# A change to a kernel

A Trainium2 kernel in Tile. Each change is traced through the code before it is run; then its result is given, and at the end why.

## The inputs

From the reference program:

~~~python
D_MODEL = 1024
BATCH = 1
SEQ = 128
DEPTH = 1
DEC_BATCH = 1
DEC_SEQ = 2048
PAST_LEN = 128
GRID_W = 64
D_MIX = D_MODEL
A_W = D_MIX // 4
B_W = D_MIX // 4
B_GROUPS = 4
B_HD = B_W // B_GROUPS
CHUNK = 128
C_W = D_MIX // 2
C_HEADS = 8
C_HD = C_W // C_HEADS
WIN_ROWS = 8
WIN_COLS = 16
Q_BLOCK = WIN_COLS
K_BLOCK = 2 * WIN_COLS
N_COL_BLOCKS = GRID_W // Q_BLOCK
CONV_K = 3
ALPHA = (2 * DEPTH) ** 0.25
BETA = (8 * DEPTH) ** -0.25
ATTN_SCALE = C_HD ** -0.5
NEG_INF = -1e30
_BRANCH_WIDTHS = (A_W, A_W, A_W, A_W, B_W, B_W, B_W, C_W, C_W, C_W, C_W)
IN_W = sum(_BRANCH_WIDTHS)
SPLIT_POINTS = tuple(sum(_BRANCH_WIDTHS[:i + 1]) for i in range(len(_BRANCH_WIDTHS) - 1))
kernel_name = "hybrid_dit_conv_gmlp_natten_step"
_first_inputs = setup_inputs
_narrow_inputs = setup_inputs
~~~

The reference program's inputs, by name, type and shape:

~~~text
x_prompt: float32 [1, 128, 1024]
x_sample: float32 [1, 2048, 1024]
cache_k: float32 [1, 1, 128, 8, 64]
cache_v: float32 [1, 1, 128, 8, 64]
c: float32 [1, 1024]
c_ctx: float32 [1024]
w_ada: float32 [1, 1024, 3072]
b_ada: float32 [1, 3072]
w_in: float32 [1, 1024, 3840]
conv_w: float32 [1, 3, 256]
gmlp_ln_g: float32 [1, 256]
gmlp_ln_b: float32 [1, 256]
w_spatial: float32 [1, 4, 128, 128]
b_spatial: float32 [1, 4, 128]
rpb: float32 [1, 8, 15, 31]
w_out: float32 [1, 1024, 1024]
ln_g: float32 [1, 1024]
ln_b: float32 [1, 1024]
~~~

## The kernel

This version passes the check below. Parts that the changes do not touch are left out, as marked.

~~~python
import heapq
from contextlib import ExitStack
# ... lines 3 to 9 stand in the diff
F32 = mybir.dt.float32
F32R = mybir.dt.float32r
F16 = mybir.dt.float16
BF16 = mybir.dt.bfloat16
I32 = mybir.dt.int32
AF = mybir.ActivationFunctionType
ALU = mybir.AluOpType
AX = mybir.AxisListType
PSUM = bass.MemoryType.PSUM
DRAM = bass.MemoryType.DRAM
P = 128
D = 1024
KB = 8
# ... lines 23 to 26 left out
HEADS = 8
# ... lines 28 to 30 left out
XA, BA, CA, GA, U0, V0, GB = 0, 256, 512, 768, 1024, 1280, 1536
Q0, K0, VV0, GC = 1792, 2304, 2816, 3328
PJ = 3
WA_BUFS = 8
T = dict(
# ... lines 36 to 61 left out
    x0=16,
    wv=14,
    rnd=(1, 2, 3, 4, 5, 6, 7, 8, 10, 11, 13),
    h16=1,
    n16=5,
    h0=18,
# ... lines 68 to 80 stand in the diff
    a_start=(7400.0, 6000.0, 5650.0, 6200.0),
    a_val=(5700.0, 7500.0, 6200.0, 5600.0),
    a_step=(700.0, 700.0, 2100.0, 2750.0, 3700.0),
    out_open=1000.0,
    a_guard=2,
    av_guard=3,
# ... lines 87 to 108 left out
def window_masks():
    import ml_dtypes
    m = np.full((P, MASK_N), -1e30, np.float32)
    for rb, rk in ((0, 0), (1, 1), (3, 2)):
        for j, jk in ((0, 0), (1, 1), (3, 2)):
            for q in range(P):
                r, c = rb * 8 + q // 16, j * 16 + q % 16
                r0 = min(max(r - 4, 0), 24)
                c0 = min(max(c - 8, 0), 48)
                v = np.full((RB_NROW[rb], 32), -1e30, np.float32)
                v[r0 - RB_ROW0[rb]:r0 - RB_ROW0[rb] + 8, c0 - COL0[j]:c0 - COL0[j] + 16] = 0.0
# ... lines 120 to 123 left out
def hybrid_step(ctx: ExitStack, tc: tile.TileContext, x_prompt, x_sample, cache_k, cache_v, c, c_ctx,
                w_ada, b_ada, w_in, conv_w, gln_g, gln_b, w_sp, b_sp, rpb, w_out, ln_g, ln_b, masks,
                y_prompt, y_sample, new_k, new_v):
    nc = tc.nc
    V, S, G, PE, SP = nc.vector, nc.scalar, nc.gpsimd, nc.tensor, nc.sync
    def open_pool(name, bufs=1, **kw):
        g = tc.tile_pool(name=name, bufs=bufs, **kw)
        return g, g.__enter__()
    def close_pool(g):
        g.__exit__(None, None, None)
    ctx.enter_context(tc.manual_schedule())
    dram = ctx.enter_context(tc.tile_pool(name="scr", bufs=1, space=DRAM))
    rp_d = dram.tile([HEADS, RP], F32, name="rp_d")
# ... lines 137 to 146 stand in the diff
    ident = cons.tile([P, P], F32, name="ident")
    make_identity(nc, ident)
    scal = cons.tile([P, 320], F32, name="scal")
    ncol = [0]
    def col(n=1):
        i = ncol[0]
        ncol[0] += n
        assert ncol[0] <= 320
        return scal[:, i:i + n]
    def pow2(bound, floor, n=1):
        inv, s = col(n), col(n)
        V.tensor_scalar(out=inv, in0=bound, scalar1=floor, scalar2=2.0 ** -14, op0=ALU.max, op1=ALU.mult)
        V.tensor_scalar(out=inv.bitcast(I32), in0=inv.bitcast(I32), scalar1=0x7F800000, scalar2=None,
                        op0=ALU.bitwise_and)
        V.tensor_scalar(out=s.bitcast(I32), in0=inv.bitcast(I32), scalar1=-1, scalar2=254 << 23,
                        op0=ALU.mult, op1=ALU.add)
        return s, inv
    def mul(*xs, const=None):
        o = col()
        if len(xs) == 1:
            V.tensor_scalar(out=o, in0=xs[0], scalar1=const, scalar2=None, op0=ALU.mult)
        else:
            V.tensor_scalar(out=o, in0=xs[0], scalar1=xs[1], scalar2=1.0 if const is None else const,
                            op0=ALU.mult, op1=ALU.mult)
# ... lines 171 to 180 stand in the diff
        mx, dg = col(), col(n)
# ... lines 182 to 189 stand in the diff
        yield lambda: V.tensor_scalar(out=t.bitcast(I32), in0=v.bitcast(I32), scalar1=1, scalar2=None,
                                      op0=ALU.logical_shift_right)
        yield lambda: V.tensor_scalar(out=y.bitcast(I32), in0=t.bitcast(I32), scalar1=-1, scalar2=0x5F3759DF,
                                      op0=ALU.mult, op1=ALU.add)
        for _ in range(3):
            yield lambda: V.tensor_tensor(out=t, in0=y, in1=y, op=ALU.mult)
            yield lambda: V.scalar_tensor_tensor(out=t, in0=t, scalar=-0.5, in1=v, op0=ALU.mult, op1=ALU.mult)
            yield lambda: V.scalar_tensor_tensor(out=y, in0=t, scalar=1.5, in1=y, op0=ALU.add, op1=ALU.mult)
    def w_dma(pool, c0, n, tag):
        st = pool.tile([P, KB, n], F32, name="wstage", tag=tag)
        SP.dma_start(out=st, in_=w_in[0, :, c0:c0 + n].rearrange("(k p) f -> p k f", p=P))
# ... lines 201 to 228 stand in the diff
        V.scalar_tensor_tensor(out=w[:, 1, ks], in0=d["st"][:, ks], scalar=d["s"], in1=w[:, 0, ks], op0=ALU.mult, op1=ALU.subtract)
    def w_scale(d):
        d["c"] = mul(d["inv"], inv_h)
    conv_sb = cons.tile([P, 2, 3], F32, name="conv_sb")
    xg, xp = open_pool("xphase", side="right")
    mg, modp = open_pool("modp", side="left")
    pg, bps = open_pool("bps", bufs=2, space=PSUM)
# ... lines 236 to 238 left out
    def x_load(i):
        xt = xp.tile([P, D], F32, name="xt", bufs=8)
        SP.dma_start(out=xt, in_=src_rows(i))
        xn_t[i] = xt
    def x_half(i, q, st):
        V.bn_stats(out=st[:, q, :], in_=xn_t[i][:, q * 512:(q + 1) * 512])
    def x_stats(i, mv):
        st = xp.tile([P, 2, 6], F32, name="bst", bufs=2)
        for q in range(2):
            x_half(i, q, st)
        V.bn_aggr(out=mv[:, 0:2], in_=st)
    def ln_steps(mv):
        yield lambda: V.tensor_scalar(out=mv[:, :, 1], in0=mv[:, :, 1], scalar1=EPS, scalar2=None, op0=ALU.add)
        yield from rsqrt_steps(mv[:, :, 1], mv[:, :, 2], mv[:, :, 3])
        yield lambda: V.scalar_tensor_tensor(out=mv[:, :, 3], in0=mv[:, :, 0], scalar=-1.0, in1=mv[:, :, 2], op0=ALU.mult, op1=ALU.mult)
    def x_seed(mv):
        v, y, t = mv[:, :, 1], mv[:, :, 2], mv[:, :, 3]
        V.tensor_scalar(out=v, in0=v, scalar1=EPS, scalar2=None, op0=ALU.add)
        V.tensor_scalar(out=t.bitcast(I32), in0=v.bitcast(I32), scalar1=1, scalar2=None, op0=ALU.logical_shift_right)
        V.tensor_scalar(out=y.bitcast(I32), in0=t.bitcast(I32), scalar1=-1, scalar2=0x5F3759DF, op0=ALU.mult, op1=ALU.add)
    def x_steps(mv):
        v, y, t = mv[:, :, 1], mv[:, :, 2], mv[:, :, 3]
        for _ in range(3):
            yield lambda: G.tensor_tensor(out=t, in0=y, in1=y, op=ALU.mult)
            yield lambda: G.tensor_tensor(out=t, in0=t, in1=v, op=ALU.mult)
            yield lambda: G.tensor_scalar(out=t, in0=t, scalar1=-0.5, scalar2=1.5, op0=ALU.mult, op1=ALU.add)
            yield lambda: G.tensor_tensor(out=y, in0=y, in1=t, op=ALU.mult)
# ... lines 266 to 268 left out
    def x_norm(i, mv):
        V.tensor_scalar(out=xn_t[i], in0=xn_t[i], scalar1=mv[:, 0:1], scalar2=mv[:, 2:3], op0=ALU.subtract, op1=ALU.mult)
    sc = modp.tile([P, KB, 2], F32, name="sc")
    sct = modp.tile([P, KB, 2], F32, name="sct")
    SP.dma_start(out=sc[:, :, 0], in_=c[0].rearrange("(k p) -> p k", p=P))
    SP.dma_start(out=sc[:, :, 1], in_=c_ctx.rearrange("(k p) -> p k", p=P))
    bt = modp.tile([16, P], F32, name="bt")
    SP.dma_start(out=bt, in_=b_ada[0, 0:2 * D].rearrange("(b p) -> b p", p=P))
    warm = col()
    G.memset(warm, 0.0)
    S.activation(out=warm, in_=warm, func=AF.Tanh)
# ... lines 280 to 291 stand in the diff
    was = {}
    def ada_dma(part, k):
        was[part, k] = modp.tile([P, D], F32, name="wa", bufs=WA_BUFS)
        SP.dma_start(out=was[part, k], in_=w_ada[0, k * P:(k + 1) * P, part * D:(part + 1) * D])
    x_load(NT - 1)
    for i in range(2 * KB):
        ada_dma(i // KB, i % KB)
    wB["v"] = dict(st=brA.tile([P, KB, 256], F32, name="wstage", tag="z"))
    for ks in VH:
        SP.dma_start(out=wB["v"]["st"][:, ks],
                     in_=w_in[0, ks.start * P:ks.stop * P, V0:V0 + 256].rearrange("(k p) f -> p k f", p=P))
    x_load(0)
    wB["u0"] = w_dma(wr, UG["u0"], P, "wring")
# ... lines 305 to 311 stand in the diff
    gln = xp.tile([P, 256], F32, name="gln")
    bln = xp.tile([P, 256], F32, name="bln")
    SP.dma_start(out=gln, in_=gln_g[0:1, :].broadcast_to([P, 256]))
    SP.dma_start(out=bln, in_=gln_b[0:1, :].broadcast_to([P, 256]))
    bsb = xp.tile([P, 2, P], F32, name="bsb")
    for g in range(4):
        SP.dma_start(out=bsb[64 * (g % 2):64 * (g % 2) + 64, g // 2, :],
                     in_=b_sp[0, g:g + 1, :].broadcast_to([64, P]))
    for i in range(3, 7):
        x_load(i)
    bt_ps = bps.tile([P, 512], F32, name="bt_ps", tag="tp")
    PE.transpose(bt_ps[:, 0:16], bt, ident[0:16, 0:16])
    bT = modp.tile([P, 16], F32, name="bT")
    V.tensor_copy(bT, bt_ps[:, 0:16])
    modT_ps = bps.tile([P, 2, 2, P], F32, name="modT_ps", tag="vps")
    V.tensor_scalar(out=bT[:, 8:16], in0=bT[:, 8:16], scalar1=1.0, scalar2=None, op0=ALU.add)
    modT = cons.tile([P, 16, 2], F32, name="modT")
    mvp = cons.tile([P, 2, 4], F32, name="mvp")
# ... lines 330 to 333 left out
    def ug_scale(cb):
        u, g = wB["u%d" % cb], wB["g%d" % cb]
        w_scale(u)
        w_scale(g)
        g["ch"] = mul(g["c"], const=0.5)
        g["cu"] = mul(g["ch"], u["c"])
    def mod_part(part):
        m4 = modp.tile([P, 2, P], F32, name="m4", bufs=2)
        S.activation(out=m4, in_=m4p[part], func=AF.Copy)
        for h in range(2):
            PE.transpose(modT_ps[:, part, h, :], m4[:, h, :], ident)
        sl = slice(8 * part, 8 * part + 8)
        for h in range(2):
            o = modT[:, sl].rearrange("p (j h) m -> p h j m", h=2)[:, h]
            bb = bT[:, sl].rearrange("p (j h) -> p h j", h=2)[:, h]
            V.tensor_tensor(out=o, in0=modT_ps[:, part, h, :].rearrange("p (j m) -> p j m", m=32)[:, :, 0:2],
                            in1=bb.rearrange("p (j o) -> p j o", o=1).to_broadcast([P, 4, 2]), op=ALU.add)
# ... lines 351 to 356 left out
    for part in range(2):
        m4p[part] = bps.tile([P, 256], F32, name="m4ps", tag="pj", bufs=3)
        for k in range(KB):
            wa = was.pop((part, k))
# ... lines 361 to 367 left out
            if part == 1 and k == 2:
                for h in range(2):
                    tp = bps.tile([P, 512], F32, name="tp", tag="tp")
# ... lines 371 to 375 left out
    V.tensor_reduce(out=mm[:, 0:1], in_=modT[:, 0:8, :], op=ALU.max, apply_absolute_value=True, axis=AX.XY)
    V.tensor_reduce(out=mm[:, 1:2], in_=modT[:, 8:16, :], op=ALU.max, apply_absolute_value=True, axis=AX.XY)
    hm = max_rows(mm, 2, bps, "sps", 1)
# ... lines 379 to 382 left out
    V.scalar_tensor_tensor(out=b1, in0=mm[:, 1:2], scalar=32.0, in1=mm[:, 0:1], op0=ALU.mult, op1=ALU.add)
    s_h, inv_h = pow2(b1, 1e-20)
    V.tensor_scalar(out=modT, in0=modT, scalar1=s_h, scalar2=None, op0=ALU.mult)
    wB["v"]["w"] = xp.tile([P, 2, KB, 256], F16, name="wB", bufs=4)
    wug = {nm: xp.tile([P, 2, KB, 256], F16, name="wB", bufs=4) for nm in "ug"}
    vam = col(2)
    for q, ks in enumerate(VH):
        V.tensor_reduce(out=vam[:, q:q + 1], in_=wB["v"]["st"][:, ks], op=ALU.max, apply_absolute_value=True, axis=AX.XY)
    V.tensor_tensor(out=vam[:, 0:1], in0=vam[:, 0:1], in1=vam[:, 1:2], op=ALU.max)
    hm = max_rows(vam[:, 0:1], 1, bps, "pj", 3)
# ... lines 393 to 397 left out
    def transposed(t0, n, k0, g):
        tp = bps.tile([P, 512], F32, name="tp", tag="tp")
# ... lines 400 to 404 left out
    def make_h(t0, n, k0, g, tp=None):
        m = 0 if t0 < LAT else 1
        late = tp is None
        if late:
            drain(("x", t0))
            tp = transposed(t0, n, k0, g)
        hf = xp.tile([P, 512], F32, name="hf", bufs=2)
# ... lines 412 to 421 left out
        if late:
            post(T['h_hi'], to_hi, ("h", t0))
            post(T['h_lo'], to_lo, ("h", t0))
# ... lines 425 to 427 left out
    side = []
# ... lines 429 to 432 left out
    def post(delay, fn, tag=()):
        now[1] += 1
        heapq.heappush(events, (now[0] + delay, now[1], fn, tag))
    def tick(ns):
        now[0] += ns
        while events and events[0][0] <= now[0]:
            heapq.heappop(events)[2]()
        if not side:
            return
        acc[0] += ns
        while side and acc[0] >= period[0]:
            acc[0] -= period[0]
            side.pop(0)()
    def drain(*tags):
        base = now[0]
        while True:
            e = min((e for e in events if not tags or any(e[3][:len(t)] == t for t in tags)), default=None)
            if e is None:
                break
            events.remove(e)
            heapq.heapify(events)
            now[0] = max(now[0], e[0])
            e[2]()
        late, now[0] = now[0] - base, base
        for i, e in enumerate(events):
            events[i] = (max(base, e[0] - late), *e[1:])
        heapq.heapify(events)
    def flush():
        while side:
            side.pop(0)()
# ... lines 463 to 469 stand in the diff
        return lambda b, k: b[:, k, t0:t0 + n]
    def tokproj(ps, w, i):
        for k in range(KB):
            for q, (a, b) in enumerate(((h_hi, 0), (h_hi, 1), (h_lo, 0))):
                PE.matmul(out=ps, lhsT=a[:, k, i * P:(i + 1) * P], rhs=w[:, b, k, :],
                          start=(k == 0 and q == 0), stop=(k == KB - 1 and q == 2))
                tick(256 / 2.4)
    def gate(ps, wd, n, pool, nm):
        th = pool.tile([P, 512], F32, name=nm, tag=nm)
        S.activation(out=th[:, :n], in_=ps, func=AF.Tanh, scale=wd["ch"])
        V.scalar_tensor_tensor(out=th[:, :n], in0=th[:, :n], scalar=1.0, in1=ps, op0=ALU.add, op1=ALU.mult)
        return th
    wV = []
# ... lines 483 to 490 stand in the diff
        cb = hp // 2
        if hp % 2 == 0:
            jobs += [("xa", cb, XA + P * cb)]
        if hp in (0, 3):
            jobs += [("ca", cb, CA + P * cb)]
# ... lines 496 to 513 stand in the diff
                     in_=bass.AP(tensor=rp_d.tensor, offset=rp_d.offset + h * RP, ap=[[0, 8], [0, 16], [1, RSL]]))
    V.tensor_tensor(out=b2, in0=mm[:, 1:2], in1=mm[:, 0:1], op=ALU.add)
    V.tensor_scalar(out=b2, in0=b2, scalar1=1024.0, scalar2=None, op0=ALU.mult)
# ... lines 517 to 523 stand in the diff
            PE.transpose(wst_ps[:, g, :], wsp[:, g, :], ident)
        S.activation(out=wspT, in_=wst_ps, func=AF.Copy)
    def load_cache():
        SP.dma_start(out=conv_sb[:, 0, :], in_=conv_w[0, :, 0:P].rearrange("t p -> p t"))
        SP.dma_start(out=conv_sb[:, 1, :], in_=conv_w[0, :, P:2 * P].rearrange("t p -> p t"))
        SP.dma_start(out=cv_sb, in_=cache_v[0, 0].rearrange("t h d -> t (h d)"))
        ck_sb = tmpA.tile([P, 512], F32, name="ck_sb", tag="cvt", bufs=2)
        SP.dma_start(out=ck_sb, in_=cache_k[0, 0].rearrange("t h d -> t (h d)"))
        rp_sb = xp.tile([HEADS, RP], F32, name="rp_sb", tag="ug", bufs=2)
        G.memset(rp_sb, 0.0)
        SP.dma_start(out=rp_sb[:, 144:144 + 480].rearrange("h (r c) -> h r c", c=PITCH)[:, :, 0:31], in_=rpb[0])
        SP.dma_start(out=rp_d, in_=rp_sb)
        return ck_sb
    def cache_max(ck_sb):
        V.tensor_reduce(out=ckm[:, 0:1], in_=ck_sb, op=ALU.max, apply_absolute_value=True, axis=AX.X)
        V.tensor_reduce(out=ckm[:, 1:2], in_=cv_sb, op=ALU.max, apply_absolute_value=True, axis=AX.X)
    def spatial(cbs, t0, n, vln, ug):
        drain(("v", t0))
        sps = bps.tile([P, 512], F32, name="sps", tag="sps", bufs=1)
        for c_, cb in enumerate(cbs):
            for i in range(n // P):
                for g in range(2):
                    PE.matmul(out=sps[64 * g:64 * g + 64, c_ * n + i * P:c_ * n + (i + 1) * P],
                              lhsT=vln[i][:, cb * P + 64 * g:cb * P + 64 * g + 64],
                              rhs=wspT[:, 2 * cb + g, :], start=True, stop=True)
        for c_, cb in enumerate(cbs):
            yb = yst.tile([P, 512], F32, name="yb", tag="yst")
            for i in range(n // P):
                V.tensor_tensor(out=yb[:, i * P:(i + 1) * P], in0=sps[:, c_ * n + i * P:c_ * n + (i + 1) * P],
                                in1=bsb[:, cb, :], op=ALU.add)
            V.scalar_tensor_tensor(out=yb[:, :n], in0=yb[:, :n], scalar=wB["g%d" % cb]["cu"], in1=ug[:, cb, :n],
                                   op0=ALU.mult, op1=ALU.mult)
            SP.dma_start(out=y_d[2 + cb, :, t0:t0 + n], in_=yb[:, :n])
    for q in range(2):
        make_h(LAT, P, 4 * q, 4, tp16[q])
        w_high(wB["v"], wB["v"]["w"], VH[q])
        w_low(wB["v"], wB["v"]["w"], VH[q])
    w_scale(wB["v"])
    x_quick(0, mvp[:, 1:2])
    ugm = [col(2), col(2)]
    for j, nm in enumerate("ug"):
        w_absmax(wB[nm + "0"], ugm[0][:, j:j + 1])
    mx1 = xp.tile([P, 4, 4], F32, name="mx", bufs=2)
    def ug_max(cb):
        hm = max_rows(ugm[cb], 2, bps, "pj", 3)
# ... lines 569 to 575 left out
    def v_part(ti):
# ... lines 577 to 580 left out
        for i in range(nb):
# ... lines 582 to 584 left out
            def v_stats(i=i):
                st = xp.tile([P, 6], F32, name="bst2", bufs=2)
                V.bn_stats(out=st, in_=vraw[:, i])
                V.bn_aggr(out=mv[:, i, 0:2], in_=st)
            post(T['v_stats'], v_stats, ("v", t0))
        def v_norm(i):
            vl = vraw[:, i]
            G.tensor_scalar(out=vl, in0=vl, scalar1=mv[:, i, 2:3], scalar2=mv[:, i, 3:4], op0=ALU.mult, op1=ALU.add)
            G.tensor_tensor(out=vl, in0=vl, in1=gln, op=ALU.mult)
            G.tensor_tensor(out=vl, in0=vl, in1=bln, op=ALU.add)
        for j, f in enumerate(ln_steps(mv[:, 0:nb])):
            post(T['v_chain'] + T['v_gap'] * j, f, ("v", t0))
        for i in range(nb):
            post(T['v_norm'] + 13 * T['v_gap'] + T['v_nstep'] * i, lambda i=i: v_norm(i), ("v", t0))
        vs[ti] = [vraw[:, i] for i in range(nb)]
    def ug_part(ti):
        t0, n = BT[ti]
        vln = vs.pop(ti)
        ug = xp.tile([P, 2, 512], F32, name="ug", bufs=2)
        for cb in range(2):
            ups = bps.tile([P, 512], F32, name="ups", tag="pj", bufs=3)
            gps = ups[:, n:2 * n] if n <= 256 else None
# ... lines 607 to 610 left out
            if gps is None:
                gps = bps.tile([P, 512], F32, name="gps", tag="pj", bufs=3)
            proj(gps, wug["g"][:, :, :, cb * P:cb * P + P], nat(t0, n), n)
            th = gate(gps, wB["g%d" % cb], n, tmpA, "th")
            V.tensor_tensor(out=ug[:, cb, :n], in0=ups, in1=th[:, :n], op=ALU.mult)
        if pend:
            spatial((0, 1) if pend[0][1] <= 256 else (1,), *pend.pop())
        pend.append((t0, n, vln, ug))
    for ti, (t0, n) in enumerate(BT):
        nb = n // P
        xs = [(BT[ti + 2][0] + i * P) // P for i in range(BT[ti + 2][1] // P)] if 0 < ti < len(BT) - 2 else []
        for i in {0: (7,), 1: (8,), 2: (9,), 3: (10, 11), 4: (12, 13), 5: (14, 15)}.get(ti, ()):
            x_load(i)
        if ti == 2:
            ck_sb = load_cache()
        est = 24 * nb * 107 + (ti, 2, 1)[min(ti, 2)] * 96 * n / 2.4
# ... lines 627 to 641 stand in the diff
            m = KB // gk
            for j in range(m):
                at = 900.0 + 400.0 * j if ti == 0 else T['h_first'] + (est - T['h_rest']) * j / (m - 0.5)
                post(at, lambda k=j * gk, n0=n0, nn=nn, gk=gk: make_h(n0, nn, k, gk), ("h", n0))
        if xs:
            tg = ("x", BT[ti + 2][0])
            mx = xp.tile([P, 4, 4], F32, name="mx", bufs=2)
            m = len(xs)
            dt = max(T['x_dt'], 0.4 * est / m)
            t_ = T['x_t0'] * est if ti > 2 else T['x_ta']
            for j, i in enumerate(xs):
                post(t_ + j * dt, lambda i=i, mx=mx, j=j: x_stats(i, mx[:, j]), tg)
            t_ += m * dt
            post(t_ + T['x_seed'], lambda mx=mx, m=m: x_seed(mx[:, 0:m]), tg)
            for j, f in enumerate(x_steps(mx[:, 0:m])):
                post(t_ + T['x_chain'] + (T['x_gap'] if ti > 2 else T['x_gapa']) * j, f, tg)
            for j, i in enumerate(xs):
                post(t_ + T['x_norm'] + j * max(T['x_nstep'], (0.55 * est - 4500.0) / m), lambda i=i, mx=mx, j=j: x_norm(i, mx[:, j]), tg)
        if ti == 1:
            for j, nm in enumerate("ug"):
                post(300.0 + 100.0 * j, lambda j=j, nm=nm: w_absmax(wB[nm + "1"], ugm[1][:, j:j + 1]))
        v_part(ti)
        if ti == 7:
            post(T['wv1_split'], lambda: split_wv(1))
        if ti == 0:
            drain(("h", BT[1][0]))
# ... lines 668 to 670 left out
            continue
        if ti == 1:
            ug_max(1)
            ug_split(1)
            ug_part(0)
# ... lines 676 to 725 stand in the diff
    def bound(am):
        b = col()
        V.tensor_scalar(out=b, in0=am, scalar1=b2, scalar2=1.02, op0=ALU.mult, op1=ALU.mult)
        return b
    def prep_v(p):
        b = bound(wV[p]["am"])
        V.tensor_tensor(out=b, in0=b, in1=cam[:, 1:2], op=ALU.max)
        s_v, iv = pow2(b, 1.0)
        inv_v.append(iv)
        wV[p]["cv"] = mul(wV[p]["c"], s_v)
        hv = v_ctx[:, 2 * p:2 * p + 2, :]
        cvs = cv_sb[:, 256 * p:256 * p + 256].rearrange("t (a b) -> t a b", a=2)
        S.activation(out=hv[:, :, 0:P], in_=cvs, func=AF.Copy, scale=s_v)
        V.scalar_tensor_tensor(out=hv[:, :, P:256], in0=cvs, scalar=s_v, in1=hv[:, :, 0:P], op0=ALU.mult, op1=ALU.subtract)
    prep_v(0)
    prep_v(1)
    for p in range(2):
        cv = wV[p]["cv"]
        for i in range(NT):
            if p == 0 and i in T['sp_i']:
                spatial((T['sp_i'].index(i),), *pend[0])
            vps = bps.tile([P, 256], F32, name="vvps", tag="vps")
            tokproj(vps, wV[p]["w"], i)
            if i < NT - 1:
                vt = xp.tile([P, 2, 256], F16, name="vt", bufs=3)
# ... lines 751 to 753 left out
            S.activation(out=vt[:, :, 0:P], in_=pv2, func=AF.Copy, scale=cv)
            V.scalar_tensor_tensor(out=vt[:, :, P:256], in0=pv2, scalar=cv, in1=vt[:, :, 0:P], op0=ALU.mult, op1=ALU.subtract)
            if i < NT - 1:
                SP.dma_start(out=v_d[i * P:(i + 1) * P, 2 * p:2 * p + 2, :], in_=vt)
            else:
                nv = xp.tile([P, 256], F32, name="nv", tag="hf", bufs=2)
# ... lines 760 to 765 stand in the diff
    pg, aps = open_pool("aps", bufs=1, space=PSUM)
    QS = ap.tile([P, 2, TOK], F16, name="QS")
    KH = ap.tile([P, 2, TOK + CTX], F16, name="KH")
    KL = ap.tile([P, 2, TOK + CTX], F16, name="KL")
    VW = ap.tile([P, 8, 4, 256], F16, name="VW")
    sgc = ap.tile([P, TOK], F32, name="sgc")
    TB = ap.tile([P, 4, 608], F32, name="TB")
    PH = ap.tile([P, 3, 2 * 640], F16, name="PH")
    msk = ap.tile([P, MASK_N], BF16, name="msk")
    SP.dma_start(out=msk, in_=masks)
    G.memset(TB, 0.0)
    G.memset(PH, 0.0)
    z = brA.tile([P, 2180], F32, name="z", tag="z")
    G.memset(z, 0.0)
# ... lines 780 to 801 left out
    def scale_raw(sig):
        for h in range(2):
            G.tensor_scalar(out=raws[h], in0=raws[h], scalar1=sig, scalar2=1.0, op0=ALU.mult, op1=ALU.mult)
# ... lines 805 to 819 left out
    class Attn:
# ... lines 821 to 829 left out
        def scores(self, u, h):
            i = 2 * u + h
            drain(("a", self.hp, i - T['a_guard']), ("at", self.hp, u))
# ... lines 833 to 873 left out
            def turn():
                drain(("av", self.hp, u - T['av_guard']))
# ... lines 876 to 910 left out
    def finish(hp):
        drain(*((t, hp) for t in ("as", "at", "a", "av")))
# ... lines 913 to 925 left out
        SP.dma_start(out=yhs[i], in_=y_d[:, :, i * P:(i + 1) * P].rearrange("f p t -> p f t"))
    def out_split(i, yh):
        yf = yhs[i]
        S.activation(out=yh[:, 0], in_=yf, func=AF.Copy)
        V.tensor_tensor(out=yh[:, 1], in0=yf, in1=yh[:, 0].bitcast(F32), op=ALU.subtract)
        yhs[i] = yh
    def first_out():
        out_load(0)
        out_load(1)
        post(T['out_split'], lambda: out_split(0, outp["op"].tile([P, 2, 8, P], F32R, name="yh0")))
# ... lines 936 to 939 left out
    def wo_split(k):
        st = outp.pop(k)
        wo = outp["wo"]
        S.activation(out=wo[:, 0, k, :], in_=st, func=AF.Copy)
        V.tensor_tensor(out=wo[:, 1, k, :], in0=st, in1=wo[:, 0, k, :].bitcast(F32), op=ALU.subtract)
        wo_dma(k + 3)
    later = []
    cidx = 0
    while cidx < len(jobs):
        kind, idx, _ = jobs[cidx]
        wd = wj[cidx]
        w = wd["w"]
        if kind == "q":
# ... lines 953 to 955 left out
            s_q, inv_q = pow2(bound(wd["am"]), 1.0)
            cq = mul(wd["c"], s_q)
        elif kind == "k":
            b = bound(wd["am"])
            V.tensor_tensor(out=b, in0=b, in1=cam[:, 0:1], op=ALU.max)
            s_k, inv_k = pow2(b, 1.0)
            ckk = mul(wd["c"], s_k)
        elif kind == "gc":
            wd["ch"] = mul(wd["c"], const=0.5)
        if kind == "ba":
            wa_ = wj[cidx]
            wg_ = wj[cidx + 1]
            wg_["ch"] = mul(wg_["c"], const=0.5)
            cvts = {}
            def conv(ti):
# ... lines 971 to 975 left out
                for q in range(3):
                    o = ct if q == 0 else tmpA.tile([P, 512], F32, name="c2")
                    G.tensor_scalar(out=o[:, :n], in0=z[:, zb + q:zb + q + n], scalar1=conv_sb[:, idx, q:q + 1], scalar2=1.0,
                                    op0=ALU.mult, op1=ALU.mult)
                    if q:
                        G.tensor_tensor(out=ct[:, :n], in0=ct[:, :n], in1=o[:, :n], op=ALU.add)
                cvts[ti] = ct
            conv(0)
        for ti, (t0, n) in enumerate(TILES):
            if kind == "ba":
                p1 = aps.tile([P, 512], F32, name="p1", tag="pj", bufs=PJ)
                proj(p1[:, :n], wa_["w"], nat(t0, n), n)
                cvt = cvts.pop(ti)
                conv(ti + 1)
                V.scalar_tensor_tensor(out=cvt[:, :n], in0=p1[:, :n], scalar=wa_["c"], in1=cvt[:, :n], op0=ALU.mult, op1=ALU.mult)
                p2 = aps.tile([P, 512], F32, name="p2", tag="pj", bufs=PJ)
                proj(p2[:, :n], wg_["w"], nat(t0, n), n)
                th = gate(p2[:, :n], wg_, n, tmpA, "th")
# ... lines 994 to 1006 stand in the diff
            mov = qmov(t0, n) if kind in ("q", "gc") else nat(t0, n)
            proj(ps, w, mov, n)
            if kind == "q":
                for u in range(4 * ti, min(4 * ti + 4, 17)):
                    drain(("as", idx - 1, u))
                S.activation(out=QS[0:64, 0, t0:t0 + n], in_=ps[0:64], func=AF.Copy, scale=cq[0:64])
                S.activation(out=QS[64:128, 1, t0:t0 + n], in_=ps[64:128], func=AF.Copy, scale=cq[64:128])
                V.scalar_tensor_tensor(out=QS[64:128, 0, t0:t0 + n], in0=ps[0:64], scalar=cq[0:64],
                                       in1=QS[0:64, 0, t0:t0 + n], op0=ALU.mult, op1=ALU.subtract)
                V.scalar_tensor_tensor(out=QS[0:64, 1, t0:t0 + n], in0=ps[64:128], scalar=cq[64:128],
                                       in1=QS[64:128, 1, t0:t0 + n], op0=ALU.mult, op1=ALU.subtract)
            elif kind == "k":
                for h in range(2):
                    a = slice(64 * h, 64 * h + 64)
                    S.activation(out=KH[a, h, t0:t0 + n], in_=ps[a], func=AF.Copy, scale=ckk[a])
                    V.scalar_tensor_tensor(out=KL[a, h, t0:t0 + n], in0=ps[a], scalar=ckk[a], in1=KH[a, h, t0:t0 + n],
                                           op0=ALU.mult, op1=ALU.subtract)
                rng = {1: (0, 1024), 3: (1024, 2048)}.get(ti)
                if ti == 0:
                    cps = aps.tile([P, P], F32, name="cps", tag="o")
                    PE.transpose(cps, ckt, ident)
                    for h in range(2):
                        a = slice(64 * h, 64 * h + 64)
                        S.activation(out=KH[a, h, TOK:], in_=cps[a], func=AF.Copy, scale=s_k[a])
                        V.scalar_tensor_tensor(out=KL[a, h, TOK:], in0=cps[a], scalar=s_k[a], in1=KH[a, h, TOK:],
                                               op0=ALU.mult, op1=ALU.subtract)
                if ti == 4:
                    rng = (2048, TOK + CTX)
                    kp = tmpA.tile([P, P], F32, name="kp", tag="th")
                    S.activation(out=kp, in_=ps, func=AF.Copy, scale=wd["c"])
                    def put_k(kp=kp, idx=idx):
                        kps = aps.tile([P, P], F32, name="kps", tag="o")
                        PE.transpose(kps, kp, ident)
                        kpt = tmpA.tile([P, P], F32, name="kpt", tag="c2")
                        S.activation(out=kpt, in_=kps, func=AF.Copy)
                        SP.dma_start(out=new_k[0, 0, :, 2 * idx:2 * idx + 2, :].rearrange("t h d -> t (h d)"), in_=kpt)
                    later.append(put_k)
# ... lines 1044 to 1048 left out
            elif kind == "gc":
                while later:
                    later.pop()()
                S.activation(out=sgc[:, t0:t0 + n], in_=ps, func=AF.Tanh, scale=wd["ch"])
                V.scalar_tensor_tensor(out=sgc[:, t0:t0 + n], in0=sgc[:, t0:t0 + n], scalar=1.0, in1=ps, op0=ALU.add, op1=ALU.mult)
            elif kind == "xa":
# ... lines 1055 to 1065 stand in the diff
            if kind == "q" and ti == 3 and idx > 0:
                finish(idx - 1)
                load_raw(idx)
                gather_v(idx)
        if kind == "k":
            sig = mul(s_q, s_k, const=8.0)
            st_["isig"] = mul(inv_q, inv_k, const=0.125)
            scale_raw(sig)
            make_tables(0)
            wgc = wj[cidx + 1]
            st_["cpv"] = mul(mul(inv_v[idx // 2], wgc["c"]), const=2.0 ** -15)
            Attn(idx, T['pace'][idx])
# ... lines 1078 to 1086 stand in the diff
    og2, o2 = open_pool("outl", side="left")
    def x_again(i):
        xts[i] = o2.tile([P, D], F32, name="xr", bufs=3)
        SP.dma_start(out=xts[i], in_=src_rows(i))
    x_again(0)
    gam = o2.tile([P, D], F32, name="gam")
    bet = o2.tile([P, D], F32, name="bet")
    gts = []
# ... lines 1095 to 1103 stand in the diff
    rs = {}
    for i in range(NT):
        if i + 1 < NT:
            out_split(i + 1, o2.tile([P, 2, 8, P], F32R, name="yh", bufs=2))
            x_again(i + 1)
        if i + 2 < NT:
            out_load(i + 2)
        yh, xt = yhs.pop(i), xts.pop(i)
        r = o2.tile([P, D], F32, name="r", bufs=3)
        last = i == NT - 1
        cuts, sw = ((0, 512, 768, D), 256) if last else ((0, 512, D), 512)
        st = o2.tile([P, 8, 6], F32, name="ost", bufs=2)
        gt = gts[0 if i < NT - 1 else 1]
        for f0, f1 in zip(cuts, cuts[1:]):
            ps = aps.tile([P, 512], F32, name="ps", tag="pj", bufs=PJ)
            ps = ps[:, :f1 - f0]
            for k in range(KB):
                for q, (a, b) in enumerate(((0, 0), (0, 1), (1, 0))):
                    PE.matmul(out=ps, lhsT=yh[:, a, k, :], rhs=wo[:, b, k, f0:f1],
                              start=(k == 0 and q == 0), stop=(k == KB - 1 and q == 2))
            a = slice(f0, f1)
            V.tensor_tensor(out=r[:, a], in0=ps, in1=gt[:, a], op=ALU.mult)
            V.scalar_tensor_tensor(out=r[:, a], in0=xt[:, a], scalar=ALPHA, in1=r[:, a], op0=ALU.mult, op1=ALU.add)
            for b in range(f0, f1, sw):
                V.bn_stats(out=st[:, b // sw, :], in_=r[:, b:b + sw])
        mv = o2.tile([P, 6], F32, name="omv", bufs=2)
        V.bn_aggr(out=mv[:, 0:2], in_=st[:, 0:D // sw])
        v, y, t = mv[:, 1:2], mv[:, 2:3], mv[:, 3:4]
        V.tensor_scalar(out=v, in0=v, scalar1=EPS, scalar2=None, op0=ALU.add)
        if last:
            cut, mid = T["cut"], T["mid"]
            V.tensor_scalar(out=mv[:, 4:5], in0=mv[:, 0:1], scalar1=-1.0, scalar2=None, op0=ALU.mult)
            S.activation(out=r[:, cut:], in_=r[:, cut:], func=AF.Identity, bias=mv[:, 4:5])
            G.tensor_tensor(out=r[:, cut:], in0=r[:, cut:], in1=gam[:, cut:], op=ALU.mult)
        V.tensor_scalar(out=t.bitcast(I32), in0=v.bitcast(I32), scalar1=1, scalar2=None, op0=ALU.logical_shift_right)
        V.tensor_scalar(out=y.bitcast(I32), in0=t.bitcast(I32), scalar1=-1, scalar2=0x5F3759DF, op0=ALU.mult, op1=ALU.add)
        for three in (3.0, 12.0, 768.0):
            V.scalar_tensor_tensor(out=t, in0=y, scalar=v, in1=y, op0=ALU.mult, op1=ALU.mult)
            V.scalar_tensor_tensor(out=y, in0=t, scalar=three, in1=y, op0=ALU.subtract, op1=ALU.mult)
        V.tensor_scalar(out=y, in0=y, scalar1=-1.0 / 8192, scalar2=None, op0=ALU.mult)
# ... lines 1144 to 1157 left out
    SP.dma_start(out=y_prompt[0, :, mid:], in_=r[:, mid:])
    SP.dma_start(out=y_prompt[0, :, :mid], in_=r[:, :mid])
# ... lines 1160 to 1166 left out
def kernel(**inputs):
# ... lines 1168 to 1176 left out
    for name, a in vals.items():
        arrays[f"in_{name}_dram"] = a
        args.append(nc.dram_tensor(f"in_{name}_dram", a.shape, _mybir.dt.from_np(a.dtype), kind="ExternalInput").ap())
    for i, (shape, dtype) in enumerate(_OUTS):
        dt = _mybir.dt.from_np(_np.dtype(dtype))
        args.append(nc.dram_tensor(f"out_{i}_dram", shape, dt, kind="ExternalOutput").ap())
# ... lines 1183 to 1186 left out
~~~

## The check

Each version is built for the chip and then run in the instruction-level simulator with its race detector on. The run must end, and the outputs must be finite and agree with the reference within bounds. A version can fail by a data race, a semaphore race, a deadlock, NaN or inf, wrong values, a read of memory that it has not written, or a refusal by the build. The simulator fills memory that was never written with NaN and refuses most reads of bytes that still belong to an earlier tile. Tile gives a tile its slot at its first write; tiles of one tag take their slots in the order in which the code first writes them, while other ready work may be reordered; a deadlock over slots is found when the kernel is built.

## Change 1, to the kernel above

~~~diff
--- before.py
+++ after.py
@@ -3,7 +3,6 @@
 import numpy as np
 import concourse.bass as bass
 import concourse.tile as tile
-import concourse.bass_isa as bass_isa
 from concourse import mybir
 from concourse.masks import make_identity
 from concourse._compat import with_exitstack
@@ -68,13 +67,15 @@
     n0=21,
     ht=9,
     ug0=16,
-    m_pow=2200.0,
-    job_dma=4900.0,
     wv1_split=5550.0,
     cache=0.3,
     wv0_max=0.18,
     wv0_split=0.7,
     wv1_max=0.2,
+    rows=1700.0,
+    bcast=3000.0,
+    slab=(800.0, 8500.0, 12000.0, 13500.0, 14700.0, 16500.0, 19500.0),
+    slab_period=12300.0,
     a_tab=1.3,
     a_half=0.5,
     pace=(6000.0, 6000.0, 4900.0, 4700.0),
@@ -137,10 +138,10 @@
     rs_d = dram.tile([HEADS, P, RSP], F32, name="rs_d")
     v_d = dram.tile([LAT, 4, 256], F16, name="v_d")
     y_d = dram.tile([8, P, TOK], F32, name="y_d")
-    g_d = dram.tile([4, D], F32, name="g_d")
+    g_d = dram.tile([2, D], F32, name="g_d")
+    wj_d = dram.tile([20, 2, P, D], F16, name="wj_d")
     cons = ctx.enter_context(tc.tile_pool(name="cons", bufs=1, side="left"))
-    wr = ctx.enter_context(tc.tile_pool(name="wr", bufs=3, side="left"))
-    wst = ctx.enter_context(tc.tile_pool(name="wst", bufs=1, side="left"))
+    wr = ctx.enter_context(tc.tile_pool(name="wr", bufs=4, side="left"))
     brA = ctx.enter_context(tc.tile_pool(name="brA", bufs=1, side="left"))
     tmpA = ctx.enter_context(tc.tile_pool(name="tmpA", bufs=1, side="left"))
     yst = ctx.enter_context(tc.tile_pool(name="yst", bufs=2, side="left"))
@@ -171,10 +172,6 @@
         return o
     ones = cons.tile([P, P], F32, name="ones")
     G.memset(ones, 1.0)
-    def all_max(x, n=1):
-        o = col(n)
-        G.partition_all_reduce(o, x, P, bass_isa.ReduceOp.absmax)
-        return o
     def max_rows(x, n, pool, tag, bufs):
         ax = pool.tile([P, 512], F32, name="ax", tag=tag, bufs=bufs)
         PE.transpose(ax[0:n, 0:P], x, ident)
@@ -182,8 +179,10 @@
         V.tensor_reduce(out=mx[0:n], in_=ax[0:n, 0:P], op=ALU.max, axis=AX.X)
         V.tensor_scalar(out=dg[0:n], in0=ident[0:n, 0:n], scalar1=mx[0:n], scalar2=None, op0=ALU.mult)
         return ax, dg
-    def max_bcast(h, n, out=None):
+    def max_bcast(h, n, fresh=False):
         ax, dg = h
+        if fresh:
+            ax = bps.tile([P, 512], F32, name="ax", tag="sps", bufs=1)
         PE.matmul(out=ax[:, P:P + n], lhsT=ones[0:n, :], rhs=dg[0:n], start=True, stop=True)
         return ax[:, P:P + n]
     def rsqrt_steps(v, y, t):
@@ -201,28 +200,10 @@
         return dict(st=st)
     def w_absmax(d, am):
         V.tensor_reduce(out=am, in_=d["st"], op=ALU.max, apply_absolute_value=True, axis=AX.XY)
-    def w_amax(*ds):
-        am = col(len(ds))
-        for i, d in enumerate(ds):
-            w_absmax(d, am[:, i:i + 1])
-        return all_max(am, len(ds))
-    def w_max(*ds, am=None):
-        if am is None:
-            am = w_amax(*ds)
+    def w_max(*ds, am):
         s, inv = pow2(am, 1e-30, len(ds))
         for i, d in enumerate(ds):
             d["am"], d["s"], d["inv"] = am[:, i:i + 1], s[:, i:i + 1], inv[:, i:i + 1]
-    def w_split(d, w, pool_engine):
-        st, s = d.pop("st"), d["s"]
-        if pool_engine:
-            G.tensor_scalar(out=st, in0=st, scalar1=s, scalar2=1.0, op0=ALU.mult, op1=ALU.mult)
-            S.activation(out=w[:, 0], in_=st, func=AF.Copy)
-            G.tensor_tensor(out=w[:, 1], in0=st, in1=w[:, 0], op=ALU.subtract)
-        else:
-            d["st"] = st
-            w_high(d, w)
-            w_low(d, w)
-        d["w"] = w
     def w_high(d, w, ks=slice(0, KB)):
         S.activation(out=w[:, 0, ks], in_=d["st"][:, ks], func=AF.Copy, scale=d["s"])
     def w_low(d, w, ks=slice(0, KB)):
@@ -280,12 +261,9 @@
     S.activation(out=sct, in_=sc, func=AF.Tanh, scale=0.5)
     V.tensor_scalar(out=sct, in0=sct, scalar1=0.5, scalar2=0.5, op0=ALU.mult, op1=ALU.add)
     V.tensor_tensor(out=sc, in0=sc, in1=sct, op=ALU.mult)
-    scz = modp.tile([P, KB, 32], F32, name="scz")
+    scz = xp.tile([P, KB, 32], F32, name="scz")
     G.memset(scz, 0.0)
     V.tensor_copy(scz[:, :, 0:2], sc)
-    sc4 = cons.tile([P, KB, 4], F32R, name="sc4")
-    S.activation(out=sc4[:, :, 0:2], in_=sc, func=AF.Copy)
-    V.tensor_tensor(out=sc4[:, :, 2:4], in0=sc, in1=sc4[:, :, 0:2].bitcast(F32), op=ALU.subtract)
     wB = {}
     VH = slice(0, 4), slice(4, KB)
     UG = {"u0": U0, "g0": GB, "u1": U0 + P, "g1": GB + P}
@@ -305,7 +283,7 @@
     wB["g0"] = w_dma(wr, UG["g0"], P, "wring")
     x_load(1)
     wB["u1"] = w_dma(wr, UG["u1"], P, "wring")
-    wB["g1"] = w_dma(wst, UG["g1"], P, "wstage")
+    wB["g1"] = w_dma(wr, UG["g1"], P, "wring")
     x_load(2)
     wsp = tmpA.tile([P, 4, P], F32, name="wsp", tag="cvt", bufs=2)
     SP.dma_start(out=wsp, in_=w_sp[0].rearrange("g p q -> p g q"))
@@ -463,7 +441,7 @@
     def proj(ps, w, mov, n):
         for k in range(KB):
             for i, (a, b) in enumerate(((0, h_hi), (0, h_lo), (1, h_hi))):
-                PE.matmul(out=ps, lhsT=w[:, a, k, :], rhs=mov(b, k), start=(k == 0 and i == 0),
+                PE.matmul(out=ps, lhsT=w(a, k) if callable(w) else w[:, a, k, :], rhs=mov(b, k), start=(k == 0 and i == 0),
                           stop=(k == KB - 1 and i == 2))
                 tick(n / 2.4)
     def nat(t0, n):
@@ -483,8 +461,23 @@
     def dma_wv(p):
         wV.append(w_dma(brA, VV0 + 256 * p, 256, "z"))
     def split_wv(p):
-        w_split(wV[p], xp.tile([P, 2, KB, 256], F16, name="wV", tag="wB", bufs=4), False)
+        w = wV[p]["w"] = xp.tile([P, 2, KB, 256], F16, name="wV", tag="wB", bufs=4)
+        w_high(wV[p], w)
+        w_low(wV[p], w)
         w_scale(wV[p])
+    def later_max(at, am, done, first=None):
+        hm = []
+        if first is not None:
+            post(at, first)
+        post(at + T['rows'], lambda: hm.append(max_rows(am, am.shape[1], bps, "sps", 1)))
+        post(at + T['bcast'], lambda: done(max_bcast(hm.pop(), am.shape[1], True)))
+    def max_wv(p, at):
+        am = col()
+        keep = col()
+        def done(mx):
+            V.tensor_copy(keep, mx)
+            w_max(wV[p], am=keep)
+        later_max(at, am, done, lambda: w_absmax(wV[p], am))
     jobs = []
     for hp in range(4):
         jobs += [("q", hp, Q0 + P * hp), ("k", hp, K0 + P * hp), ("gc", hp, GC + P * hp)]
@@ -496,18 +489,66 @@
         if hp % 2 == 1:
             jobs += [("ba", cb, BA + P * cb), ("ga", cb, GA + P * cb)]
     wj = {}
-    def job_dma(n):
-        if n < len(jobs):
-            wj[n] = w_dma(wst, jobs[n][2], P, "wstage")
-    def job_max(n):
-        if n < len(jobs):
-            am = w_amax(wj[n])
-            post(T['m_pow'], lambda: w_max(wj[n], am=am), ("jm", n))
-    def job_split(n):
-        if n < len(jobs):
-            drain(("jm", n))
-            w_split(wj[n], wr.tile([P, 2, KB, P], F16, name="wring"), True)
-            w_scale(wj[n])
+    slabs = [("q", 0, Q0), ("k", 0, K0), ("gc", 0, GC), ("xa", 0, XA), ("ca", 0, CA), ("q", 2, Q0 + 256),
+             ("k", 2, K0 + 256), ("ba", 0, BA), ("ga", 0, GA), ("gc", 2, GC + 256)]
+    number = {(kind, idx): n for n, (kind, idx, _) in enumerate(jobs)}
+    raw_, half, top = {}, {}, {}
+    def slab_load(i):
+        c0 = slabs[i][2]
+        raw_[i] = []
+        for q in range(2):
+            t = xp.tile([P, 4, 256], F32, name="wraw", tag="xt", bufs=8)
+            SP.dma_start(out=t, in_=w_in[0, q * 512:q * 512 + 512, c0:c0 + 256].rearrange("(k p) f -> p k f", p=P))
+            raw_[i].append(t)
+    def slab_absmax(i):
+        am = col(2)
+        for q in range(2):
+            V.tensor_reduce(out=am[:, q:q + 1], in_=raw_[i][q], op=ALU.max, apply_absolute_value=True, axis=AX.XY)
+        V.tensor_tensor(out=am[:, 0:1], in0=am[:, 0:1], in1=am[:, 1:2], op=ALU.max)
+        top[i] = am
+    def slab_rows(i):
+        top[i] = max_rows(top[i][:, 0:1], 1, bps, "sps", 1)
+    def slab_bcast(i):
+        mx = max_bcast(top[i], 1, True)
+        am = col()
+        V.tensor_copy(am, mx)
+        kind, idx, _ = slabs[i]
+        d = {}
+        w_max(d, am=am)
+        w_scale(d)
+        top[i] = d["s"]
+        for e in range(2):
+            wj[number[kind, idx + e]] = dict(d)
+    def slab_high(i):
+        half[i] = []
+        for q in range(2):
+            o = xp.tile([P, 2, 2, 4, P], F16, name="wsp16", tag="xt", bufs=8)
+            S.activation(out=o[:, :, 0], in_=raw_[i][q].rearrange("p k (e f) -> p e k f", e=2), func=AF.Copy, scale=top[i])
+            half[i].append(o)
+    def slab_low(i):
+        for q in range(2):
+            o = half[i][q]
+            for e in range(2):
+                V.scalar_tensor_tensor(out=o[:, e, 1], in0=raw_[i][q][:, :, e * P:e * P + P], scalar=top[i], in1=o[:, e, 0],
+                                       op0=ALU.mult, op1=ALU.subtract)
+    def slab_store(i):
+        kind, idx, _ = slabs[i]
+        for q in range(2):
+            for e in range(2):
+                SP.dma_start(out=wj_d[number[kind, idx + e], q], in_=half[i][q][:, e].rearrange("p a k f -> p (a k f)"))
+    def slab_posts():
+        steps = (slab_load, slab_absmax, slab_rows, slab_bcast, slab_high, slab_low, slab_store)
+        for i in range(len(slabs)):
+            for f, at in zip(steps, T['slab']):
+                post(max(500.0, at + i * T['slab_period'] - 6000.0 * (f is slab_load)), lambda f=f, i=i: f(i), ("w", i))
+    loaded = [0]
+    def job_load(upto):
+        while loaded[0] <= min(upto, len(jobs) - 1):
+            n = loaded[0]
+            t = wr.tile([P, 2, 2, 4, P], F16, name="wring")
+            SP.dma_start(out=t.rearrange("p q a k f -> p q (a k f)"), in_=wj_d[n].rearrange("q p x -> p q x"))
+            wj[n]["w"] = lambda a, k, t=t: t[:, k // 4, a, k % 4, :]
+            loaded[0] += 1
     def skew_bias(h):
         SP.dma_start(out=bass.AP(tensor=rs_d.tensor, offset=rs_d.offset + h * P * RSP,
                                  ap=[[16 * RSP + 32, 8], [RSP + 1, 16], [1, RSL]]),
@@ -517,7 +558,7 @@
     BT = [(LAT, 128), (0, 128), (128, 128), (256, 256), (512, 256), (768, 256), (1024, 512), (1536, 512)]
     wspT = xp.tile([P, 4, P], F32, name="wspT")
     cv_sb = xp.tile([P, 512], F32, name="cv_sb")
-    ckm = col(2)
+    ckm, cam = col(2), col(2)
     def prep_consts():
         wst_ps = bps.tile([P, 4, P], F32, name="wst_ps", tag="sps", bufs=1)
         for g in range(4):
@@ -627,15 +668,15 @@
         if ti == 0:
             post(1200.0, lambda: x_quick(1, mx1[:, 0:1]), ("x", P))
         if ti == 3:
-            post(T['cache'] * est, lambda: cache_max(ck_sb))
+            later_max(T['cache'] * est, ckm, lambda mx: V.tensor_copy(cam, mx), lambda: cache_max(ck_sb))
             dma_wv(0)
         if ti == 6:
-            post(T['wv0_max'] * est, lambda: w_max(wV[0]))
+            max_wv(0, T['wv0_max'] * est)
             post(T['wv0_split'] * est, lambda: split_wv(0))
             post(0.7 * est, lambda: dma_wv(1))
         if ti == 7:
-            job_dma(0)
-            post(T['wv1_max'] * est, lambda: w_max(wV[1]))
+            max_wv(1, T['wv1_max'] * est)
+            slab_posts()
         if ti + 1 < len(BT):
             n0, nn = BT[ti + 1]
             gk = 512 // nn
@@ -676,50 +717,42 @@
         ug_part(ti)
         if ti + 1 < len(BT):
             drain(("h", BT[ti + 1][0]))
-    drain()
-    gps4 = [bps.tile([4, 512], F32, name="gp%d" % g, tag="tp") for g in range(2)]
+    drain(("v",), ("x",), ("h",))
     gws = {}
     def gate_dma(k):
         if k < KB:
-            gws[k] = xp.tile([P, D], F32, name="wa", tag="xt", bufs=8)
+            gws[k] = xp.tile([P, D], F32, name="wa", tag="ug", bufs=2)
             SP.dma_start(out=gws[k], in_=w_ada[0, k * P:(k + 1) * P, 2 * D:3 * D])
     def gate_block(k):
-        if k > 0:
-            ws = gws.pop(k - 1)
-            for g in range(2):
-                for q in range(2):
-                    PE.matmul(out=gps4[g], lhsT=sc4[:, k - 1, :], rhs=ws[q][:, g * 512:(g + 1) * 512],
-                              start=(k == 1 and q == 0), stop=(k == KB and q == 1))
-        if k < KB:
-            wh = xp.tile([P, D], F32R, name="wah", tag="xt", bufs=8)
-            wl = xp.tile([P, D], F32R, name="wal", tag="xt", bufs=8)
-            S.activation(out=wh, in_=gws[k], func=AF.Copy)
-            V.tensor_tensor(out=wl, in0=gws[k], in1=wh.bitcast(F32), op=ALU.subtract)
-            gws[k] = wh, wl
+        if k == 0:
+            gws["p"] = bps.tile([P, 256], F32, name="gps", tag="pj", bufs=3)
+        wa = gws.pop(k)
+        for j in range(4):
+            PE.matmul(out=gws["p"][32 * j:32 * j + 32, :], lhsT=scz[:, k, :], rhs=wa[:, 256 * j:256 * j + 256],
+                      start=(k == 0), stop=(k == KB - 1))
         gate_dma(k + 2)
     def gate_end():
-        gba = xp.tile([4, D], F32, name="gba", tag="xt", bufs=8)
-        G.memset(gba, 0.0)
-        SP.dma_start(out=gba[0:2], in_=b_ada[0:1, 2 * D:3 * D].broadcast_to([2, D]))
-        for g in range(2):
-            V.tensor_tensor(out=gba[:, g * 512:(g + 1) * 512], in0=gps4[g], in1=gba[:, g * 512:(g + 1) * 512], op=ALU.add)
-        SP.dma_start(out=g_d, in_=gba)
-    gate_dma(0)
-    gate_dma(1)
-    for k in range(KB + 1):
+        gba = xp.tile([P, 256], F32, name="gba", tag="hf", bufs=2)
+        for j in range(4):
+            SP.dma_start(out=gba[32 * j:32 * j + 32, :],
+                         in_=b_ada[0:1, 2 * D + 256 * j:2 * D + 256 * j + 256].broadcast_to([32, 256]))
+        V.tensor_tensor(out=gba, in0=gws["p"], in1=gba, op=ALU.add)
+        for j in range(4):
+            SP.dma_start(out=g_d[:, 256 * j:256 * j + 256], in_=gba[32 * j:32 * j + 2, :])
+    def gate_first():
+        gate_dma(0)
+        gate_dma(1)
+    for h in range(HEADS):
+        side.append(lambda h=h: skew_bias(h))
+        if h == 2:
+            side.append(gate_first)
+        if h > 2:
+            side.append(lambda k=h - 3: gate_block(k))
+    for k in range(5, KB):
         side.append(lambda k=k: gate_block(k))
     side.append(gate_end)
-    side.append(lambda: job_max(0))
-    side.append(lambda: job_split(0))
-    side.append(lambda: job_dma(1))
-    for h in range(HEADS):
-        side.append(lambda h=h: skew_bias(h))
-    side.append(lambda: job_max(1))
-    side.append(lambda: job_split(1))
-    side.append(lambda: job_dma(2))
     acc[0] = 0.0
     period[0] = T['vv_period']
-    cam = all_max(ckm, 2)
     v_ctx = cons.tile([P, 4, 256], F16, name="v_ctx")
     v_pr = cons.tile([P, 4, 256], F16, name="v_pr")
     inv_v = []
@@ -760,6 +793,8 @@
                 S.activation(out=nv, in_=vps, func=AF.Copy, scale=wV[p]["c"])
                 SP.dma_start(out=new_v[0, 0, :, 4 * p:4 * p + 4, :].rearrange("t h d -> t (h d)"), in_=nv)
     flush()
+    drain(("w",))
+    job_load(2)
     close_pool(pg)
     close_pool(xg)
     ag, ap = open_pool("attn", side="right")
@@ -994,13 +1029,8 @@
                 ya = yst.tile([P, 512], F32, name="ya", tag="yst")
                 V.scalar_tensor_tensor(out=ya[:, :n], in0=th[:, :n], scalar=wg_["ch"], in1=cvt[:, :n], op0=ALU.mult, op1=ALU.mult)
                 SP.dma_start(out=y_d[idx, :, t0:t0 + n], in_=ya[:, :n])
-                if ti == 0:
-                    job_max(cidx + 2)
-                elif ti == 1:
-                    job_split(cidx + 2)
-                    post(T['job_dma'], lambda c=cidx + 3: job_dma(c))
-                elif ti == 3:
-                    job_max(cidx + 3)
+                if ti == 1:
+                    job_load(cidx + 3)
                 continue
             ps = aps.tile([P, 512], F32, name="pj", tag="pj", bufs=PJ)
             ps = ps[:, :n]
@@ -1055,11 +1085,8 @@
                 S.activation(out=zr(t0, n), in_=ps, func=AF.Copy, scale=wd["c"])
             elif kind == "ca":
                 V.scalar_tensor_tensor(out=zr(t0, n), in0=ps, scalar=wd["c"], in1=zr(t0, n), op0=ALU.mult, op1=ALU.mult)
-            if ti == 0:
-                job_max(cidx + 2)
-            elif ti == 1:
-                job_split(cidx + 2)
-                post(T['job_dma'], lambda c=cidx + 3: job_dma(c))
+            if ti == 1:
+                job_load(cidx + 3)
             if kind == "q" and ti == 3:
                 ckt = tmpA.tile([P, P], F32, name="ckt", tag="c2")
                 SP.dma_start(out=ckt, in_=cache_k[0, 0, :, 2 * idx:2 * idx + 2, :].rearrange("t h d -> t (h d)"))
@@ -1078,9 +1105,6 @@
             if idx == 3:
                 post(T['a_start'][3] + 17 * T['pace'][3] + T['a_step'][-1] + T['a_val'][3] + T['out_open'], lambda: (finish(3), open_out()))
         cidx += 2 if kind == "ba" else 1
-        if kind == "ba":
-            job_split(cidx + 1)
-            job_dma(cidx + 2)
     drain()
     close_pool(hg)
     op_, og, wo = outp["op"], outp["og"], outp["wo"]
@@ -1095,9 +1119,6 @@
     for m in range(2):
         g_ = o2.tile([P, D], F32, name="gt%d" % m)
         SP.dma_start(out=g_, in_=g_d[m:m + 1, :].broadcast_to([P, D]))
-        g2 = o2.tile([P, D], F32, name="g2", tag="r", bufs=3)
-        SP.dma_start(out=g2, in_=g_d[2 + m:3 + m, :].broadcast_to([P, D]))
-        G.tensor_tensor(out=g_, in0=g_, in1=g2, op=ALU.add)
         gts.append(g_)
     SP.dma_start(out=gam, in_=ln_g[0:1, :].broadcast_to([P, D]))
     SP.dma_start(out=bet, in_=ln_b[0:1, :].broadcast_to([P, D]))
~~~

### Trace

1. Hunks in order.
- The `bass_isa` import goes. `T` loses `m_pow` and `job_dma`, and gains `rows`, `bcast`, `slab`, `slab_period`.
- `g_d` shrinks to [2, D] and `wj_d` [20,2,P,D] F16 is new. Pool `wr` goes from 3 to 4 bufs and `wst` is removed.
- `all_max`, `w_amax` and `w_split` are gone. `max_bcast` gains `fresh`, which takes a new `sps` tile.
- `scz` moves from `modp` to `xp`. `sc4` is gone. `g1` stages in `wring`.
- `proj` accepts a callable weight. `later_max`, `max_wv`, the `slab_*` functions and `job_load` are new.
- `cam` is a column pair filled at ti 3.
- The full `drain()` becomes `drain(("v",), ("x",), ("h",))`. The gate matmul uses `scz`, tags `ug`, `pj` and `hf`. `side` is rebuilt.
- The job loop calls `job_load(cidx + 3)` at ti 1. The output phase drops `g2`.

2. Removed names. Printed users of `all_max`, `w_amax`, `w_split`, `sc4`, `gps4` and `wst` all go with the diff. `w_max` now requires `am`. Its calls in the unprinted lines cannot be seen, so nothing is claimed about them.

3. Column budget, `assert ncol[0] <= 320`. Old per job: absmax 1, all_max 1, pow2 2, scale 1, so 5 × 20 = 100. New per slab: `col(2)`, mx 1, dg 1, am 1, pow2 2, mul 1, so 8 × 10 = 80. Each wV goes from 2 to 4 (am, keep, mx, dg), +4 in all. The cache part adds mx 1 and dg 2, +3. The total falls by 13 and the assertion holds.

4. Does `max_bcast(..., fresh=True)` lock the single `sps` slot? `max_rows` writes ax by transpose, and V reads it into `mx` in the same call. `dg` is in SBUF. The second tile waits only for that issued V read. A `spatial` between the two steps takes and finishes its own tile without a `tick`. The matmul writes columns P:P+n and only those are returned and copied. With n=2, `ones[0:2]` against diagonal `dg[0:2]` gives each maximum in its own column.

5. Are the maxima in place before use? Ti 3: est = 24·2·107 + 96·256/2.4 = 15376. The cache maximum starts at 4613 and its broadcast is at 7613, inside that trip's about 15360 ns. Ti 6: est = 30752. Absmax is at 5535, `w_max` at 8535, `split_wv(0)` at 21526, and `dma_wv(1)` at the same time with a later sequence number. Ti 7: the broadcast comes at 6150 + 3000 = 9150. `split_wv(1)` is posted after `v_part`'s 10240 ns, so it falls near 15790.

6. These events carry tag `()`, and `e[3][:1] == ("v",)` is false for them, so the narrowed drain would skip them. Trip 7 ticks 10240 plus four projections of 5120, about 30720, so every one has fired. The shift in `drain` keeps the order of these events through `max(base, ...)` plus sequence numbers. `prep_v(0)` and `prep_v(1)` find `am`, `c` and `cam` written.

7. Slab steps. Slab 0: load 500, absmax 8500, rows 12000, bcast 13500, high 14700, low 16500, store 19500. Slab 1: load 7100, high 27000. Slab 2: load 19400. Slab 9: load 105500, store 130200. Trip 7 plus 34 × 2560 gives about 117760, and `drain(("w",))` before `close_pool` runs the rest.

8. Could tag `xt`, 8 slots of 4096 B, lock? First writes go L0, L1, H0, L2: eight tiles. H1 at 27000 takes slots of L0, whose last reader, low 0, is issued at 16500. L3 at 31700 takes slots of H0 (store at 19500) or L1 (low at 28800). Each wait is on an instruction issued earlier. The x tiles of the last token tile were consumed by `make_h` before ti 7, by `drain(("h", BT[ti + 1][0]))`. No cycle here.

9. Layout. `wraw` [P,4,256] is 4096 B and `wsp16` [P,e,a,k,f] F16 is 4096 B. High writes `o[:, :, 0]`, [P,2,4,128], from "p e k f"; low writes `o[:, e, 1]`. The store sends 1024 elements (a k f) to `wj_d[n, q]`. The load fills `t[p,q,a,k,f]`, read as `t[:, k // 4, a, k % 4, :]`. For k=5 that is q=1, row 1 of the half, w_in rows 512+128, which is block 5. Correct.

10. Pairing. Each slab covers two adjacent 128-column blocks; `number[kind, idx + e]` for ten slabs hits q, k, gc 0..3 and xa, ca, ba, ga 0..1: 20 keys, all present. The shared maximum bounds both halves, so scales stay safe and cost little precision.

11. `wr` slots. `job_load(2)` fills 0..2; job 0 at ti 1 loads 3. Job 1 loads 4 into job 0's slot, whose matmuls are issued. For "ba" at c: live c..c+3; the next job is c+2 and loads c+4 and c+5 over c and c+1, both finished. The last is capped at 19. The store-to-load order through `wj_d` is a tracked DRAM tile dependency, and the semaphore wait is what the Trainium skill's DMA page demands of a DMA that reads another's output.

12. Gate. `gps` is [P,256] in one bank, with four outputs at partitions 32j. `start` at k=0 clears bits; does j=1 wipe j=0? The Trainium skill's PSUM page limits the clearing to the quadrants written, so the groups are independent. `scz` has 32 columns, so every row is written before the whole-tile add. Rows 32j and 32j+1 are c and c_ctx, stored to `g_d[:, 256j:...]`. The moved `scz` lives in `xp`, still open. `gba` takes 1024 B of an `hf` slot of 2048 B.

13. The `ug` tag has 2 slots, and the last `ug` tile stays live in `pend[0]` until `spatial` runs at the two `T['sp_i']` steps. `gate_first` is the fourth side item and needs both slots. If it came well before the second `spatial`, the SP queue would block on `gate_dma(1)`. The following `vt` stores would queue behind it, `vt` (3) and `vps` (2) would fill, and PE could not reach `spatial`. `sp_i` and `vv_period` are left out. The three skews ahead put the request at four periods. Nothing printed shows the bad order, and this remains open.

14. Space. `wr` 4 × 4096 equals the old 3 + 1. `xp` gains 1024 B, `modp` loses 1024 B and `cons` loses 128 B. The total cannot be formed. PSUM tags stay tp 2, pj 3, vps 2, sps 1.

15. Weighing. Weights, scales, gate and DRAM staging all agree. The riskiest new access is `gate_dma(1)` in tag `ug`, closed only by the delay `if h == 2`; the riskiest data path, `wj_d`, is closed by `drain(("w",))` before `job_load(2)`. A pass is forecast, with a slot deadlock as the residual risk.

Verdict before the run: it passes the check (chance of passing: 77 in 100).

### Result

The version passed the check. It also gave the right result on a Trainium2 chip.

## Why change 1 passed

A near version deadlocked:

~~~text
DeadlockException: Deadlock detected!
Tile sps_2595 (needed by I-2596, InstMatmult from kernel.py::585) is waiting for a slot of tag 'sps' (without tag= or offset=, a tile's tag is its name) of pool 'bps' (bufs=1); all of that tag's slots are held by ax_2585.
If the tiles on a line above must be live at the same time, raise bufs= for their tag or give some of them another tag.
  line 1202, in kernel: with _tile.TileContext(nc) as tc:
~~~

From that version to this one:

~~~diff
--- before.py
+++ after.py
@@ -180,6 +180,8 @@
         V.tensor_scalar(out=dg[0:n], in0=ident[0:n, 0:n], scalar1=mx[0:n], scalar2=None, op0=ALU.mult)
         return ax, dg
-    def max_bcast(h, n, out=None):
+    def max_bcast(h, n, fresh=False):
         ax, dg = h
+        if fresh:
+            ax = bps.tile([P, 512], F32, name="ax", tag="sps", bufs=1)
         PE.matmul(out=ax[:, P:P + n], lhsT=ones[0:n, :], rhs=dg[0:n], start=True, stop=True)
         return ax[:, P:P + n]
@@ -469,5 +471,5 @@
             post(at, first)
         post(at + T['rows'], lambda: hm.append(max_rows(am, am.shape[1], bps, "sps", 1)))
-        post(at + T['bcast'], lambda: done(max_bcast(hm.pop(), am.shape[1])))
+        post(at + T['bcast'], lambda: done(max_bcast(hm.pop(), am.shape[1], True)))
     def max_wv(p, at):
         am = col()
@@ -508,5 +510,5 @@
         top[i] = max_rows(top[i][:, 0:1], 1, bps, "sps", 1)
     def slab_bcast(i):
-        mx = max_bcast(top[i], 1)
+        mx = max_bcast(top[i], 1, True)
         am = col()
         V.tensor_copy(am, mx)
~~~

The weakest place is the single `sps` slot of `bps`. `max_rows(..., bps, "sps", 1)` and `max_bcast` run as separate timed events: 1300 ns apart in `later_max`, 1500 ns apart for a slab. `spatial` may be issued between them, and it takes an `sps` tile from the same slot.

In the near version the late matmul wrote into the old `ax`, so that tile stayed live until the broadcast. The message shows `sps_2595`, needed by I-2596, waiting while `ax_2585` holds the only slot. The broadcast matmul into `ax_2585`, whose result V must still copy out before the tile ends, stands later in PE's order than I-2596, so the slot can never come free. The message does not name which maximum made `ax_2585`; a `later_max` or slab pair is likely.

In this version `if fresh:` with `ax = bps.tile([P, 512], F32, name="ax", tag="sps", bufs=1)` ends the first tile at V's `tensor_reduce`, issued inside `max_rows`. The result waits in SBUF as `dg`. The second tile is taken, written and copied out within one event, so neither is live across `spatial`.

The rule, that a tile keeps its slot until its last accessor, comes from the message and Tile's slot handling.

The trace in hindsight. The forecast was right. Step 4 decided it: it asked about the single `sps` slot, ended the first tile at V's read, and saw that `spatial` "takes and finishes its own tile". The near version's deadlock confirms that risk. Step 15 nevertheless ranked `gate_dma(1)` as the riskiest access, not this slot.

The column count (-13), event times, tile sizes and ring slots recount as written.

Step 13 rested on the left-out `sp_i` and `vv_period`; the result settles its doubt, since no slot deadlock over `ug` arose. Step 2's unseen `w_max` calls and step 14's unformed space total are settled by the build.

To carry over. When a helper that fills and later rewrites a PSUM tile is split into separately timed events, check whether the tile stays live across another user of the same one-slot tag, and whether the value carried between the events lives in SBUF instead.
